# A change to a kernel

A Trainium2 kernel in raw Bass. Each change is traced through the code before it is run; then its result is given, and at the end why.

## The inputs

From the reference program:

~~~python
D_MODEL = 1024
BATCH = 1
SEQ = 1024
DEPTH = 1
DEC_BATCH = 8
DEC_SEQ = 4
PAST_LEN = 8192
PAGE_SIZE = 128
D_CONV = D_MODEL // 2
D_POOL = D_MODEL - D_CONV
D_MIX = D_CONV + D_POOL
CONV_WIDTH = 31
CONV_CTX = CONV_WIDTH - 1
CONV_HEADS = 8
POOL_WINDOWS = (2, 4, 8, 16)
N_POOL_GROUPS = len(POOL_WINDOWS)
POOL_GROUP = D_POOL // N_POOL_GROUPS
POOL_CTX = max(POOL_WINDOWS) - 1
N_MEM = 256
X_HEADS = 4
X_HEAD_DIM = D_MODEL // X_HEADS
D_FF = 4 * D_MODEL
LN_EPS = 1e-5
DN_ALPHA = (2.0 * DEPTH) ** 0.25
DN_BETA = (8.0 * DEPTH) ** -0.25
kernel_name = "hybrid_conv_pool_xattn_decoder_step"
_drawn_inputs = setup_inputs
def setup_inputs(seed: int = 0) -> dict:
    key = jax.random.key(seed)
    ks = iter(jax.random.split(key, 40))
    nrm = lambda shape, scale: jax.random.normal(next(ks), shape, jnp.float32) * scale
    d_in = 2 * D_CONV + D_POOL
    return {
        "x_prompt": nrm((BATCH, SEQ, D_MODEL), 1.0),
        "x_sample": nrm((DEC_BATCH, DEC_SEQ, D_MODEL), 1.0),
        "mem_prompt": nrm((BATCH, N_MEM, D_MODEL), 1.0),
        "cache_mem_k": nrm((DEPTH, DEC_BATCH, N_MEM, X_HEADS, X_HEAD_DIM), 1.0),
        "cache_mem_v": nrm((DEPTH, DEC_BATCH, N_MEM, X_HEADS, X_HEAD_DIM), DN_BETA),
        "state_conv": nrm((DEPTH, DEC_BATCH, CONV_CTX, D_CONV), 0.5),
        "state_pool": nrm((DEPTH, DEC_BATCH, POOL_CTX, D_POOL), 1.0),
        "w_in": nrm((DEPTH, D_MODEL, d_in), D_MODEL ** -0.5),
        "b_in": nrm((DEPTH, d_in), 0.02),
        "conv_w": nrm((DEPTH, CONV_WIDTH, D_CONV), CONV_WIDTH ** -0.5),
        "conv_b": nrm((DEPTH, D_CONV), 0.02),
        "gn_g": 1.0 + nrm((DEPTH, D_CONV), 0.02),
        "gn_b": nrm((DEPTH, D_CONV), 0.02),
        "pool_w": nrm((DEPTH, N_POOL_GROUPS, POOL_GROUP, POOL_GROUP), POOL_GROUP ** -0.5),
        "pool_scale": 1.0 + nrm((DEPTH, D_POOL), 0.1),
        "w_out": nrm((DEPTH, D_MIX, D_MODEL), D_MIX ** -0.5 * DN_BETA),
        "ln1_g": 1.0 + nrm((DEPTH, D_MODEL), 0.02),
        "ln1_b": nrm((DEPTH, D_MODEL), 0.02),
        "xq_w": nrm((DEPTH, D_MODEL, D_MODEL), D_MODEL ** -0.5),
        "xk_w": nrm((DEPTH, D_MODEL, D_MODEL), D_MODEL ** -0.5),
        "xv_w": nrm((DEPTH, D_MODEL, D_MODEL), D_MODEL ** -0.5 * DN_BETA),
        "xo_w": nrm((DEPTH, D_MODEL, D_MODEL), D_MODEL ** -0.5 * DN_BETA),
        "ln2_g": 1.0 + nrm((DEPTH, D_MODEL), 0.02),
        "ln2_b": nrm((DEPTH, D_MODEL), 0.02),
        "w1": nrm((DEPTH, D_MODEL, D_FF), D_MODEL ** -0.5),
        "b1": nrm((DEPTH, D_FF), 0.02),
        "w2": nrm((DEPTH, D_FF, D_MODEL), D_FF ** -0.5 * DN_BETA),
        "b2": nrm((DEPTH, D_MODEL), 0.02),
        "ln3_g": 1.0 + nrm((DEPTH, D_MODEL), 0.02),
        "ln3_b": nrm((DEPTH, D_MODEL), 0.02),
    }
def setup_inputs(seed=0):
    import zlib
    import numpy as np
    out = dict(_drawn_inputs(seed))
    spreads = {}
    factors = {'b_in': 2.689,
     'conv_b': 6.293,
     'gn_g': 21.4,
     'gn_b': 22.128,
     'ln1_g': 2.729,
     'ln1_b': 2.741,
     'ln2_g': 2.706,
     'ln2_b': 2.747,
     'b1': 4.62,
     'b2': 18.826,
     'ln3_g': 7.581,
     'ln3_b': 8.015,
     'pool_scale': 3.84}
    for name, (base, spread) in spreads.items():
        noise = np.random.default_rng([zlib.crc32(name.encode()), seed]).standard_normal(out[name].shape)
        drawn = base * np.exp(spread * noise) if base else spread * noise
        out[name] = __import__('jax').numpy.asarray(drawn.astype(out[name].dtype))
    for name, factor in factors.items():
        out[name] = (out[name] * factor).astype(out[name].dtype)
    return out
~~~

## The kernel

This version passes the check below. Parts that the changes do not touch are left out, as marked.

~~~python
from contextlib import ExitStack
import concourse.bass as bass
from concourse import mybir
P = 128
D = 1024
NB = D // P
TP = 1024
SB, ST = 8, 4
TS = SB * ST
T = TP + TS
D_CONV = 512
CB = D_CONV // P
PB = 4
# ... lines 14 to 16 left out
PCTX = 15
NMEM = 256
HEADS = 4
FF = 4096
FFG = 4
GB = FF // P // FFG
ALPHA = 2.0 ** 0.25
SCALE = 256.0 ** -0.5
EPS = 1e-5
CHUNKS = ((0, 384), (384, 768), (768, 1056))
TILES = tuple(128 * t for t in range(8)) + (T - P,)
NT = len(TILES)
SLAB = NB * P
EXT = TP + CTX
DEXT = ST + CTX
PEXT = TP + PCTX
DPEXT = ST + PCTX
BLK = 2 * T
S_K, S_A, S_P0, S_V, S_P2, S_E1, S_E2, S_XQ, S_XO, S_FF = 0, 8, 16, 18, 26, 28, 32, 36, 44, 52
NSLAB = S_FF + FFG * 2 * GB
# ... lines 37 to 46 left out
SIX = {b: 1 for b in range(6)}
LN_MEAN = {6: 2, 7: 1}
def times(n, banks):
    return {b: n * k for b, k in banks.items()}
LINEAR = (times(4, SIX), (2, 5))
ONE_BANK = ({0: 4, 3: 4}, (0, 3))
ONE_PAIR = (SIX, (2, 5))
# ... lines 54 to 66 stand in the diff
    FREED[_name], FILLED[_name] = dict(_n), dict(_f)
    for _b, _k in _uses.items():
        _n[_b] += _k
        _f[_b] += 0 if _b in _silent else _k
def decoder_step(nc, xT, memT, slabs, pool_w, params, consts, conv_state, pool_state, dec_kv,
# ... lines 72 to 78 left out
    O_XH = BASE
    O_XL = O_XH + NB * T * 4
    O_Q = O_XL + NB * T * 4
    O_W = O_Q + NB * BLK * 4
# ... lines 83 to 86 left out
    O_SMALL = O_CON + NCONST * 4
    def at(name, shape, dt, offset):
        return nc.alloc_sbuf_tensor_at(name, shape, dt, offset=offset)
    xh = at("x_high", [P, NB, T], f32r, O_XH)
    xl = at("x_low", [P, NB, T], f32r, O_XL)
    xf = at("x_full", [P, NB, T], f32, O_XL)
# ... lines 93 to 97 left out
    wh = at("w_high", [P, 2, SLAB], f32r, O_W + 2 * SLAB * 4)
    wl = at("w_low", [P, 2, SLAB], f32r, O_W + 4 * SLAB * 4)
# ... lines 100 to 102 left out
    vh = at("v_high", [P, 2, D], f32r, O_KV + 16384)
    vl = at("v_low", [P, 2, D], f32r, O_KV + 24576)
    vf = at("v_full", [P, 2, D], f32, O_KV + 24576)
    s = at("scratch", [P, 4, T], f32, O_S)
    prob = at("prob", [P, 2, HEADS * NMEM], f32, O_S)
    pth = at("prob_t_high", [P, 2, 4, 2 * P], f32r, O_S + 8192)
    ptl = at("prob_t_low", [P, 2, 4, 2 * P], f32r, O_XH)
    qz = at("dec_q", [P, NB, SB, HEADS * ST], f32, O_XH + 2 * T * 4)
    dkv = at("dec_kv", [P, RING, D], f32, O_XH + 3 * T * 4)
    dprob = at("dec_prob", [HEADS * ST, SB, NMEM], f32, O_S)
# ... lines 113 to 119 stand in the diff
    par = at("params", [P, NPAR], f32, O_PAR)
    con = at("consts", [P, NCONST], f32, O_CON)
    small = at("small", [P, 80], f32, O_SMALL)
    ones = at("ones", [P, 1], f32, O_SMALL + 320)
    poolw = qf[:, CB - 1, BLK - PB * P:BLK]
    inv128, inv64, ident = con[:, 0:P], con[:, P:2 * P], con[:, 2 * P:3 * P]
    def col(name, i=0, n=1):
        c = COLS[name] + i
        return par[:, c:c + n] if isinstance(c, int) else par[:, bass.ds(c, n)]
    ps = [ctx.enter_context(nc.psum_tensor(f"bank{b}", [P, 512], f32)) for b in range(8)]
    sems = {}
    def sem(name):
        if name not in sems:
            sems[name] = ctx.enter_context(nc.semaphore(name))
        return sems[name]
    full = [sem(f"bank_full{b}") for b in range(8)]
    free = [sem(f"bank_free{b}") for b in range(8)]
    split_done, used = sem("split_done"), sem("slab_used")
    class Own:
        def __init__(self, eng, name):
            self.eng, self.sem, self.n = eng, sem(name), 0
        def done(self, ins):
            ins.then_inc(self.sem, 1)
            self.n += 1
            return self.n
        def wait(self, n=None):
            self.eng.wait_ge(self.sem, self.n if n is None else n)
        def link(self, ins):
            self.done(ins)
            self.wait()
# ... lines 150 to 155 left out
    def over_blocks(ap, n=NB):
        return ap.unsqueeze(1).broadcast_to([P, n, ap.shape[-1]])
    def slab_arrived(eng, stage, n, p, c, i, last=2):
        b = 3 * p + c
        if c == last:
            eng.wait_ge(used, n + 1)
        else:
            eng.wait_ge(full[b], FILLED[stage][b] + i + 1)
        return b
# ... lines 165 to 167 left out
    def _(sp):
        def load(n, p):
            sp.dma_start(raw[:, p, :], slabs[bass.ds(n, 1)].rearrange("a p n -> p (a n)")).then_inc(sem(f"raw_in{p}"), 16)
        load(0, 0)
        load(1, 1)
        with sp.Fori(1, (S_XO + 4) // 2) as i:
            for p in range(2):
                sp.wait_ge(split_done, 2 * i + p - 1)
                load(2 * i + p, p)
        sp.wait_ge(sem("x_restored"), 2 * NB)
        for n in range(4 * SB):
            if n >= RING:
                sp.wait_ge(sem("dec_used"), n - RING + 1)
            sp.dma_start(dkv[:, n % RING, :], dec_kv[n]).then_inc(sem(f"dec_in{n % RING}"), 16)
        with sp.Fori((S_XO + 4) // 2, NSLAB // 2) as i:
            for p in range(2):
# ... lines 184 to 190 stand in the diff
        sp.wait_ge(sem("v_out"), 16)
        sp.wait_ge(sem("conv_out"), 32 * CB)
        for g in range(PB):
            sp.wait_ge(sem(f"pool_out{g}"), 32)
    @block.gpsimd
    def _(pool):
        high_done = sem("high_done")
        one = ones[:].broadcast_to([P, SLAB])
        pool.memset(ones[:], 1.0).then_inc(sem("one_set"), 1)
        pool.wait_ge(sem("one_set"), 1)
        def split(n, p, turn):
            pool.wait_ge(sem(f"raw_in{p}"), 16 * (turn + 1))
            if not (isinstance(n, int) and n < 2):
                pool.wait_ge(used, n - 1)
                pool.sem_inc(sem("slot_turned"), 1)
            pool.tensor_tensor(wh[:, p, :], raw[:, p, :], one, ALU.mult).then_inc(high_done, 1)
            pool.wait_ge(high_done, n + 1)
            pool.tensor_tensor(wl[:, p, :], raw[:, p, :], wh[:, p, :].bitcast(f32), ALU.subtract).then_inc(split_done, 1)
        def splits(lo, hi):
            with pool.Fori(lo // 2, hi // 2) as i:
                for p in range(2):
                    split(2 * i + p, p, i)
# ... lines 213 to 218 left out
        pool.memset(qf[:, CB:CB + 2, 0:PCTX], 0.0).then_inc(sem("pad_done"), 1)
        splits(2, 10)
        for i in range(CB):
            split(10 + 2 * i, 0, 5 + i)
            for b in range(6):
                pool.wait_ge(free[b], FREED["A"][b] + i + 1)
            pool.tensor_tensor(qf[:, i, CTX:EXT], s[:, 3, 0:TP], s[:, 2, 0:TP], ALU.mult).then_inc(sem("u_done"), 1)
            pool.tensor_tensor(conv_dec(i)[:, :, CTX:DEXT], by_request(s[:, 3, TP:T]), by_request(s[:, 2, TP:T]),
                               ALU.mult).then_inc(sem("u_done"), 1)
            split(11 + 2 * i, 1, 5 + i)
        splits(18, 28)
        pool.memset(qf[:, CB + 2:CB + 4, 0:PCTX], 0.0).then_inc(sem("pad_done"), 1)
        pool.wait_ge(used, S_E1)
        restore(0)
        restore(1)
        split(28, 0, 14)
# ... lines 235 to 241 stand in the diff
        pool.wait_ge(sem("x_restored"), NB + 3)
        pool.memset(qz[:], 0.0).then_inc(sem("dec_q_zero"), 1)
        pool.wait_ge(sem("dec_q_zero"), 1)
        pool.wait_ge(sem("q_low"), 24)
        for h in range(HEADS):
# ... lines 247 to 253 stand in the diff
            if not (isinstance(n, int) and n == 0):
                pe.wait_ge(free[b], n)
        def product(out, w_high, w_low, x_high, x_low, first, last):
# ... lines 257 to 274 stand in the diff
            return q[:, k, 0, a:z], q[:, k, 1, a:z]
        def mem_parts(k, a, z):
            return mem[:, 0, k, a:z], mem[:, 1, k, a:z]
        def pairs(stage, n0, lo, hi, parts, chunks=CHUNKS, ready=None):
            with pe.Fori(lo, hi) as i:
                for p in range(2):
                    slab(stage, n0 + 2 * i + p, p, i, parts, chunks, ready)
        def first_pair(stage, n0, parts, chunks=CHUNKS, ready=None):
            for p in range(2):
                slab(stage, n0 + p, p, 0, parts, chunks, ready if p == 0 else None)
# ... lines 285 to 294 left out
        with pe.Fori(0, 4) as i:
            for p in range(2):
                pe.wait_ge(split_done, S_V + 2 * i + p + 1)
                for mt in range(2):
# ... lines 299 to 302 left out
                    for k in range(4):
                        w = slice(k * 256, (k + 1) * 256)
                        last = product(ps[b][:, 0:256], mem[:, 0, 4 * p + k, m], mem[:, 1, 4 * p + k, m],
                                       wh[:, p, w], wl[:, p, w], p == 0 and k == 0, p == 1 and k == 3)
                    if mt == 1:
                        last.then_inc(used, 1)
                    elif p == 1:
                        last.then_inc(full[b], 1)
        first_pair("P2", S_P2, x_parts)
        pe.wait_ge(sem("pool_w_in"), 16)
        for g in range(PB):
            pe.wait_ge(sem("delta_done"), 2 * (g + 1))
            for c, (a, z) in enumerate(CHUNKS):
                b = 3 * (g % 2) + c
                take(b, FREED["PM"][b] + g // 2)
                w = poolw[:, g * P:(g + 1) * P]
                zp = min(z, TP)
                last = pe.matmul(ps[b][:, 0:zp - a], w, qf[:, CB + g, PCTX + a:PCTX + zp], start=True, stop=True)
# ... lines 321 to 341 stand in the diff
                o = TILES[t] - CHUNKS[c][0]
                last = pe.transpose(ps[bank][:, o:o + P], tiles[:, t, :], ident)
            last.then_inc(full[bank], 1)
        for i in range(CB):
            pe.wait_ge(sem("conv_kept"), i + 1)
            for c, (a, z) in enumerate(CHUNKS):
                b = 3 * (i % 2) + c
                take(b, FREED["GM"][b] + i // 2)
                pe.matmul(ps[b][:, 0:z - a], inv64, qf[:, i, a:z], start=True, stop=True).then_inc(full[b], 1)
        take(6, FREED["GS"][6])
        for i in range(CB):
            pe.wait_ge(sem("gn_sq"), i + 1)
            for t, t0 in enumerate(TILES):
                o = (i * NT + t) * 2
                last = pe.matmul(ps[6][:, o:o + 2], qf[:, i, T + t0:T + t0 + P], col("half", 0, 2), start=True, stop=True)
        last.then_inc(full[6], 1)
        for i in range(CB):
# ... lines 359 to 392 stand in the diff
                b = 2 * (t % 2) + h // 2
                if h % 2 == 0:
                    take(b, FREED["ATT"][b] + t // 2)
                o = (h % 2) * NMEM
                for k in range(2):
                    f = 2 * h + k
                    tok = slice(t * P, (t + 1) * P)
                    last = product(ps[b][:, o:o + NMEM], q[:, f, 0, tok], q[:, f, 1, tok], kh[:, f, :], kl[:, f, :],
                                   k == 0, k == 1)
                if h % 2 == 1:
                    last.then_inc(full[b], 1)
        def prob_transposes(i, hh):
            for t in range(2):
# ... lines 406 to 408 left out
                for j in range(4):
                    m = (4 * hh + j) * P
                    last = pe.transpose(ps[b][:, j * P:(j + 1) * P], prob[:, t, m:m + P], ident)
                last.then_inc(full[b], 1)
        def values(i, hh):
            pe.wait_ge(sem("prob_t_low"), 2 * (2 * i + hh) + 2)
            for f in range(4):
# ... lines 416 to 418 left out
                for mt in range(2):
                    w = slice((4 * hh + f) * P, (4 * hh + f + 1) * P)
                    j = 2 * (f // 2) + mt
                    last = product(ps[b][:, (f % 2) * 2 * P:(f % 2 + 1) * 2 * P], vh[:, mt, w], vl[:, mt, w],
# ... lines 423 to 438 left out
        ROWS = HEADS * ST
# ... lines 440 to 442 left out
        def dec_scores(n):
            b = n % 4
            take(b, FREED["DEC"][b] + n // 4)
            for k in range(2):
                keys = dec_chunk(2 * n + k)
                for f in range(4):
                    last = pe.matmul(ps[b][0:ROWS, 0:NMEM], qz[:, 4 * k + f, n, :], keys[:, f * NMEM:(f + 1) * NMEM],
                                     start=(k == 0 and f == 0), stop=(k == 1 and f == 3))
                last.then_inc(sem("dec_used"), 1)
        def dec_transposes(n):
# ... lines 453 to 455 left out
            for mt in range(2):
                last = pe.transpose(ps[b][:, mt * ROWS:(mt + 1) * ROWS], dprob[:, n, mt * P:(mt + 1) * P],
                                    ident[0:ROWS, 0:ROWS])
            last.then_inc(sem("dec_pt_full"), 1)
        def dec_values(n):
# ... lines 461 to 464 left out
            for mt in range(2):
                vals = dec_chunk(2 * SB + 2 * n + mt)
                for j in range(2):
                    last = pe.matmul(ps[b + j][0:ROWS, :], dpt[:, n, mt, :], vals[:, j * 512:(j + 1) * 512],
                                     start=(mt == 0), stop=(mt == 1))
                last.then_inc(sem("dec_used"), 1)
        def dec_pick(n):
            pe.wait_ge(sem("dec_o"), 2 * (n + 1))
            for f in range(NB):
                h = f // 2
                last = pe.matmul(ps[2][:, f * TS + n * ST:f * TS + (n + 1) * ST], dout[:, n % 2, f * P:(f + 1) * P],
                                 ident[0:ROWS, h * ST:(h + 1) * ST], start=True, stop=True)
            last.then_inc(sem("dec_picked"), 1)
# ... lines 478 to 485 left out
        take(2, FREED["DEC"][2] + 2)
        for n in range(1, SB):
            dec_values(n)
            dec_pick(n - 1)
# ... lines 490 to 502 stand in the diff
                    pe.wait_ge(sem("hidden_low"), 24 * g + 21)
# ... lines 504 to 514 stand in the diff
        def load(out, in_, name):
            act.dma_start(out, in_).then_inc(sem(name), 16)
        load(memf[:, 1], memT, "mem_in")
        load(par[:], params, "const_in")
        load(con[:], consts, "const_in")
        for b in range(NB):
            load(xf[:, b, :], xT[:, b, :], f"x_in{b}")
        for i in range(CB):
# ... lines 523 to 527 left out
        act.copy(mem[:, 0], memf[:, 1]).then_inc(sem("mem_high"), 1)
# ... lines 529 to 533 left out
            act.copy(xh[:, j, :], xf[:, j, :]).then_inc(sem("x_high"), 1)
# ... lines 535 to 555 left out
        def pool_inputs(stage, n0, g0):
            for p in range(2):
                g = g0 + p
                for c, (a, z) in enumerate(CHUNKS):
                    b = slab_arrived(act, stage, n0 + p, p, c, 0)
                    zp = min(z, TP)
                    ins = act.activation(qf[:, CB + g, PCTX + a:PCTX + zp], ps[b][:, 0:zp - a], ACT.Identity,
                                         bias=col("b_in", 2 * CB + g))
                    if z > TP:
                        own.done(ins)
                        ins = act.activation(pool_dec(g)[:, :, PCTX:DPEXT], by_request(ps[b][:, zp - a:z - a]),
# ... lines 567 to 608 left out
            act.wait_ge(sem("gn_d"), 3 * (i + 1))
# ... lines 610 to 613 left out
        for i in range(CB):
            if i == 3:
                act.wait_ge(full[2], FILLED["GT"][2] + 1)
            src = small[:, 18 * i:18 * (i + 1)].rearrange("p (t g) -> p t g", g=2)
            for g in range(2):
                ins = act.copy(spread[:, i % 3, :, 64 * g:64 * (g + 1)],
# ... lines 620 to 622 left out
                else:
                    own.wait()
                    ins.then_inc(sem("gn_spread_half"), 1)
                    act.wait_ge(sem("gn_spread_half"), i + 1)
                    act.sem_inc(sem("gn_spread"), 1)
        for i in range(CB):
            act.wait_ge(sem("gn_n"), 3 * (i + 1))
            act.activation(qf[:, i, T:2 * T], qf[:, i, 0:T], ACT.Silu, scale=col("gn_g", i), bias=col("gn_b", i))\
                .then_inc(sem("gn_out"), 1)
            act.wait_ge(sem("gn_out"), i + 1)
            act.copy(q[:, i, 0, :], qf[:, i, T:2 * T]).then_inc(sem("mix_high"), 1)
        def ln(n, scr):
            for c, (a, z) in enumerate(CHUNKS):
# ... lines 636 to 658 stand in the diff
                    b = slab_arrived(act, "XQ", S_XQ + 2 * i + p, p, c, i)
                    act.copy(q[:, bass.ds(2 * i + p, 1), 0, a:z], ps[b][:, 0:z - a].unsqueeze(1)).then_inc(sem("q_high"), 1)
        def prob_exp(t):
            act.wait_ge(sem("neg_max"), t + 1)
            for h in range(HEADS):
                b = 2 * (t % 2) + h // 2
                if t >= 2 and h == 0:
                    f = 4 + t % 2
                    act.wait_ge(full[f], FILLED["ATT"][f] + 2 * (t // 2))
                ins = act.activation(prob[:, t % 2, h * NMEM:(h + 1) * NMEM], ps[b][:, (h % 2) * NMEM:(h % 2 + 1) * NMEM],
                                     ACT.Exp, bias=small[:, 8 * (t % 2) + h:8 * (t % 2) + h + 1], scale=SCALE,
                                     accum_out=small[:, 16 + 8 * (t % 2) + h:16 + 8 * (t % 2) + h + 1])
                ins.then_inc(sem("exp_done"), 1)
                if h % 2:
                    act.wait_ge(sem("exp_done"), 4 * t + h + 1)
                    act.sem_inc(free[b], 1)
# ... lines 675 to 706 left out
        def dec_out(n):
# ... lines 708 to 711 left out
            for j in range(2):
                act.copy(dout[:, n % 2, j * 512:(j + 1) * 512], ps[b + j][0:R, :]).then_inc(sem("dec_o"), 1)
            act.wait_ge(sem("dec_o"), 2 * (n + 1))
            for j in range(2):
                act.sem_inc(free[b + j], 1)
        for n in range(SB):
            act.wait_ge(sem("dec_max"), n + 1)
            act.activation(dprob[:, n, :], ps[n % 4][0:R, 0:NMEM], ACT.Exp, bias=small[0:R, 48 + n:49 + n], scale=SCALE,
                           accum_out=small[0:R, 56 + n:57 + n]).then_inc(free[n % 4], 1)
# ... lines 721 to 723 left out
        dec_out(0)
        dec_prob_t(SB - 1)
        for n in range(1, SB):
            dec_out(n)
# ... lines 728 to 734 stand in the diff
                for p in range(2):
                    j = 2 * i + p
                    for c, (a, z) in enumerate(CHUNKS):
                        done = 24 * g + 3 * j + c
                        b = slab_arrived(act, stage, n0 + j, p, c, i)
                        if done >= 6:
                            act.wait_ge(sem("square"), done - 5)
                        act.activation(relu[:, p, a:z], ps[b][:, 0:z - a], ACT.Relu, bias=col("b1", GB * g + j))\
                            .then_inc(free[b], 1)
                        act.wait_ge(sem("square"), done + 1)
                        act.copy(q[:, j, 0, a:z], qf[:, j, T + a:T + z]).then_inc(sem("hidden_high"), 1)
        ln(3, s3)
    @block.vector
    def _(dve):
        own = Own(dve, "dve_own")
        stt, tt, ts = dve.scalar_tensor_tensor, dve.tensor_tensor, dve.tensor_scalar
# ... lines 751 to 753 left out
            dve.wait_ge(sem("x_high"), j + 1)
# ... lines 755 to 779 left out
        def window(g):
# ... lines 781 to 783 left out
            src, sdec = qf[:, CB + g, 0:PEXT], pool_dec(g)
# ... lines 785 to 823 left out
                .then_inc(sem("mix_low"), 1)
        e1 = Own(dve, "e1_sum")
        for j in range(NB):
# ... lines 827 to 829 left out
            m, turn = j % 2, j // 2
# ... lines 831 to 837 left out
        for i in range(CB):
# ... lines 839 to 842 left out
            for c in range(3):
                b = 3 * (i % 2) + c
                dve.wait_ge(free[b], FREED["GM"][b] + i // 2 + 1)
                dve.sem_inc(sem("gn_d"), 1)
        dve.wait_ge(free[6], FREED["GS"][6] + 1)
        dve.reciprocal(small[:, 0:72], small[:, 0:72]).then_inc(sem("gn_rstd"), 1)
        for i in range(CB):
            for c, (a, z) in enumerate(CHUNKS):
                b = 3 * (i % 2) + c
                dve.wait_ge(full[b], FILLED["GT"][b] + i // 2 + 1)
                tt(qf[:, i, a:z], qf[:, i, a:z], ps[b][:, 0:z - a], ALU.mult).then_inc(free[b], 1)
            for c in range(3):
                b = 3 * (i % 2) + c
                dve.wait_ge(free[b], FREED["GT"][b] + i // 2 + 1)
                dve.sem_inc(sem("gn_n"), 1)
        for i in range(CB):
# ... lines 859 to 923 stand in the diff
                    b = 3 * p + c
                    dve.wait_ge(sem("q_high"), 6 * i + 3 * p + c + 1)
                    f = bass.ds(2 * i + p, 1)
                    tt(q[:, f, 1, a:z], ps[b][:, 0:z - a].unsqueeze(1), q[:, f, 0, a:z].bitcast(f32), ALU.subtract)\
                        .then_inc(free[b], 1)
        for b in range(6):
            dve.wait_ge(free[b], FREED["XQ"][b] + 4)
        dve.sem_inc(sem("q_low"), 24)
        def neg_max(t, bank0, heads):
# ... lines 933 to 936 left out
            own.wait()
            ts(small[:, o:o + heads], small[:, o:o + heads], -SCALE, None, ALU.mult).then_inc(sem("neg_max"), 1)
# ... lines 939 to 990 left out
        def dec_max(n):
# ... lines 992 to 994 left out
            ts(c, c, -SCALE, None, ALU.mult).then_inc(sem("dec_max"), 1)
        def dec_norm(n):
            b = n % 4
            dve.wait_ge(free[b], FREED["DEC"][b] + n // 4 + 1)
            own.link(dve.reciprocal(small[0:R, 64 + n:65 + n], small[0:R, 56 + n:57 + n]))
            ts(dprob[:, n, :], dprob[:, n, :], small[0:R, 64 + n:65 + n], None, ALU.mult).then_inc(sem("dec_prob"), 1)
# ... lines 1001 to 1003 left out
                dec_norm(n - 1)
        dec_norm(SB - 1)
        dve.wait_ge(sem("o_high"), 17)
        tt(q[:, :, 1, TP:T], ps[2][:, 0:NMEM].rearrange("p (f n) -> p f n", n=TS), q[:, :, 0, TP:T].bitcast(f32),
# ... lines 1008 to 1032 stand in the diff
                p = j % 2
                for c, (a, z) in enumerate(CHUNKS):
                    done = 24 * g + 3 * j + c
                    dve.wait_ge(free[3 * p + c], FREED[f"W1{g}"][3 * p + c] + j // 2 + 1)
                    full_part = qf[:, j, T + a:T + z]
                    tt(full_part, relu[:, p, a:z], relu[:, p, a:z], ALU.mult).then_inc(sem("square"), 1)
                    dve.wait_ge(sem("hidden_high"), done + 1)
                    tt(q[:, j, 1, a:z], full_part, q[:, j, 0, a:z].bitcast(f32), ALU.subtract).then_inc(sem("hidden_low"), 1)
                if g == 0:
                    own.link(ts(acc[:, j, :], xh[:, j, :].bitcast(f32), ALPHA, col("b2", j), ALU.mult, ALU.add))
                    own.link(stt(acc[:, j, :], xl[:, j, :].bitcast(f32), ALPHA, acc[:, j, :], ALU.mult, ALU.add))
            if g < FFG - 1:
                for j in range(NB):
                    p, i = j % 2, j // 2
                    for c, (a, z) in enumerate(CHUNKS):
                        b = slab_arrived(dve, f"W2{g}", n0 + GB + j, p, c, i)
                        tt(acc[:, j, a:z], acc[:, j, a:z], ps[b][:, 0:z - a], ALU.add).then_inc(free[b], 1)
# ... lines 1050 to 1057 stand in the diff
           ln1_g, ln1_b, xq_w, xk_w, xv_w, xo_w, ln2_g, ln2_b, w1, b1, w2, b2, ln3_g, ln3_b):
    import numpy as np
    import concourse.bacc as bacc
    from concourse import mybir as mb
    from concourse.bass_utils import run_bass_kernel_spmd as run
# ... lines 1063 to 1120 left out
~~~

## The check

Each version is built for the chip and then run in the instruction-level simulator with its race detector on. The run must end, and the outputs must be finite and agree with the reference within bounds. A version can fail by a data race, a semaphore race, a deadlock, NaN or inf, wrong values, a read of memory that it has not written, or a refusal by the build. The simulator fills memory that was never written with NaN and refuses most reads of bytes that still belong to an earlier tile.

## Change 1, to the kernel above

~~~diff
--- before.py
+++ after.py
@@ -54,13 +54,13 @@
 HALVES = (times(4, SIX), (5,))
 STAGES = [("K", *ONE_BANK), ("A", *LINEAR), ("P0", *ONE_PAIR), ("V", {0: 4, 3: 4}, (3,)), ("P2", *ONE_PAIR),
           ("PM", times(2, SIX), ()), ("E1", *HALVES), ("GM", times(2, SIX), ()), ("GS", {6: 1}, ()),
-          ("GT", times(2, SIX), ()), ("E2", *HALVES), ("C1", LN_MEAN, ()), ("S1", {6: 1}, ()), ("T1", SIX, ()),
+          ("GT", times(2, SIX), ()), ("E2", *HALVES), ("C1", LN_MEAN, ()), ("T1", SIX, ()),
           ("XQ", *LINEAR), ("ATT", {0: 4, 1: 4, 2: 4, 3: 4, 4: 8, 5: 8, 6: 8, 7: 8}, ()),
-          ("DEC", {0: 6, 1: 6, 2: 3, 3: 2, 4: 4, 5: 4, 6: 4, 7: 4}, tuple(range(8))), ("XO", *LINEAR), ("C2", LN_MEAN, ()), ("S2", {6: 1}, ()),
+          ("DEC", {0: 6, 1: 6, 2: 3, 3: 2, 4: 4, 5: 4, 6: 4, 7: 4}, tuple(range(8))), ("XO", *LINEAR), ("C2", LN_MEAN, ()),
           ("T2", SIX, ())]
 for _g in range(FFG):
     STAGES += [(f"W1{_g}", *LINEAR), (f"W2{_g}", *LINEAR)]
-STAGES += [("C3", LN_MEAN, ()), ("S3", {6: 1}, ()), ("T3", SIX, ())]
+STAGES += [("C3", LN_MEAN, ()), ("T3", SIX, ())]
 FREED, FILLED = {}, {}
 _n, _f = {b: 0 for b in range(8)}, {b: 0 for b in range(8)}
 for _name, _uses, _silent in STAGES:
@@ -113,7 +113,6 @@
     dpt = at("dec_prob_t", [P, SB, 2, HEADS * ST], f32, O_S + 8192)
     dout = at("dec_out", [HEADS * ST, 2, D], f32, O_XH)
     spread = at("gn_spread", [P, 3, NT, P], f32, O_S)
-    lnspread = at("ln_spread", [P, 2, NT, P], f32, O_Q)
     acc = at("ffn_sum", [P, NB, T], f32, O_KV)
     relu = at("relu", [P, 2, T], f32, O_KV + NB * T * 4)
     s3 = at("ln3_scratch", [P, 4, T], f32, O_XH)
@@ -184,7 +183,7 @@
                 sp.wait_ge(split_done, 2 * i + p - 1)
                 load(2 * i + p, p)
         for c, (a, z) in enumerate(CHUNKS):
-            sp.wait_ge(sem("y_ready"), c + 1)
+            sp.wait_ge(sem("x_norm"), NB * (6 + c + 1))
             sp.dma_start(yT[:, :, a:z], xf[:, :, a:z]).then_inc(sem("y_out"), 16)
         sp.wait_ge(sem("y_out"), 48)
         sp.wait_ge(sem("k_out"), 16)
@@ -235,7 +234,18 @@
         split(29, 1, 14)
         for b in range(2, NB):
             restore(b)
-        splits(30, 46)
+        splits(30, 36)
+        pool.wait_ge(sem("gn_d"), 3 * CB)
+        pool.memset(inv64, 1.0 / D).then_inc(sem("inv_d_set"), 1)
+        splits(36, 38)
+        def ln_low(n):
+            for c, (a, z) in enumerate(CHUNKS):
+                for j in range(NB):
+                    pool.wait_ge(sem("x_norm_high"), NB * (3 * (n - 1) + c) + j + 1)
+                    pool.tensor_tensor(xl[:, j, a:z], xf[:, j, a:z], xh[:, j, a:z].bitcast(f32), ALU.subtract)\
+                        .then_inc(sem("x_norm_low"), 1)
+        ln_low(1)
+        splits(38, 46)
         pool.wait_ge(used, S_XQ + 8)
         for b in range(NB):
             restore(b)
@@ -247,7 +257,9 @@
             part = [q[:, 2 * h:2 * h + 2, j, TP:T].bitcast(f32).rearrange("p f (n t) -> p f n t", n=SB) for j in range(2)]
             pool.tensor_tensor(qz[:, 2 * h:2 * h + 2, :, h * ST:(h + 1) * ST], part[0], part[1], ALU.add)\
                 .then_inc(sem("dec_q"), 1)
-        splits(46, NSLAB)
+        splits(46, S_FF + 2)
+        ln_low(2)
+        splits(S_FF + 2, NSLAB)
     @block.tensor
     def _(pe):
         def take(b, n):
@@ -257,18 +269,32 @@
             pe.matmul(out, w_high, x_high, start=first, stop=False)
             pe.matmul(out, w_high, x_low, start=False, stop=False)
             return pe.matmul(out, w_low, x_high, start=False, stop=last)
-        def slab(stage, n, p, i, parts, chunks=CHUNKS, ready=None):
+        def slab_chunk(stage, p, c, i, parts, a, z, ready, signal):
+            b = 3 * p + c
+            take(b, FREED[stage][b] + i)
+            for k in range(NB):
+                if ready:
+                    ready(c, k)
+                w = slice(k * P, (k + 1) * P)
+                high, low = parts(k, a, z)
+                last = product(ps[b][:, 0:z - a], wh[:, p, w], wl[:, p, w], high, low, k == 0, k == NB - 1)
+            last.then_inc(signal, 1)
+        def slab(stage, n, p, i, parts, chunks=CHUNKS, ready=None, after=None):
             pe.wait_ge(split_done, n + 1)
             for c, (a, z) in enumerate(chunks):
-                b = 3 * p + c
-                take(b, FREED[stage][b] + i)
-                for k in range(NB):
-                    if ready:
-                        ready(c, k)
-                    w = slice(k * P, (k + 1) * P)
-                    high, low = parts(k, a, z)
-                    last = product(ps[b][:, 0:z - a], wh[:, p, w], wl[:, p, w], high, low, k == 0, k == NB - 1)
-                last.then_inc(used if c == len(chunks) - 1 else full[b], 1)
+                slab_chunk(stage, p, c, i, parts, a, z, ready, used if c == len(chunks) - 1 else full[3 * p + c])
+                if after:
+                    after(c)
+        def pair_by_chunks(stage, n0, ready):
+            for c, (a, z) in enumerate(CHUNKS):
+                for p in range(2):
+                    if c == 0:
+                        pe.wait_ge(split_done, n0 + p + 1)
+                    slab_chunk(stage, p, c, 0, x_parts, a, z, ready if p == 0 else None, used if c == 2 else full[3 * p + c])
+        def last_pair(stage, n0, parts, n):
+            slab(stage, n0, 0, 3, parts)
+            slab(stage, n0 + 1, 1, 3, parts, after=lambda c: ln_stats(n, c - 1) if c else None)
+            ln_stats(n, 2)
         def x_parts(k, a, z):
             return xh[:, k, a:z], xl[:, k, a:z]
         def q_parts(k, a, z):
@@ -321,21 +347,22 @@
                 if z > TP:
                     last = pe.matmul(ps[b][:, zp - a:z - a], w, pool_dec(g)[:, :, PCTX:DPEXT], start=True, stop=True)
                 last.then_inc(full[b], 1)
-        def half(stage, n0, k0):
-            with pe.Fori(0, 2) as i:
-                for p in range(2):
-                    pe.wait_ge(split_done, n0 + 2 * i + p + 1)
-                    for m in range(2):
-                        for c, (a, z) in enumerate(CHUNKS):
-                            b = 3 * m + c
-                            take(b, FREED[stage][b] + 2 * i + p)
-                            for k in range(4):
-                                w = slice((m * 4 + k) * P, (m * 4 + k + 1) * P)
-                                last = product(ps[b][:, 0:z - a], wh[:, p, w], wl[:, p, w],
-                                               *q_parts(k0 + k, a, z), k == 0, k == 3)
-                            last.then_inc(used if b == 5 else full[b], 1)
+        def half_slab(stage, n, p, turn, k0, after=None):
+            pe.wait_ge(split_done, n + 1)
+            for m in range(2):
+                for c, (a, z) in enumerate(CHUNKS):
+                    b = 3 * m + c
+                    take(b, FREED[stage][b] + turn)
+                    for k in range(4):
+                        w = slice((m * 4 + k) * P, (m * 4 + k + 1) * P)
+                        last = product(ps[b][:, 0:z - a], wh[:, p, w], wl[:, p, w], *q_parts(k0 + k, a, z), k == 0, k == 3)
+                    last.then_inc(used if b == 5 else full[b], 1)
+                    if after and m == 1:
+                        after(c)
         pe.wait_ge(sem("mix_low"), PB)
-        half("E1", S_E1, CB)
+        with pe.Fori(0, 2) as i:
+            for p in range(2):
+                half_slab("E1", S_E1 + 2 * i + p, p, 2 * i + p, CB)
         def spread_back(stage, bank, i, c, tiles):
             take(bank, FREED[stage][bank] + i)
             for t in range(3 * c, min(3 * c + 3, NT)):
@@ -359,34 +386,36 @@
             pe.wait_ge(sem("gn_spread"), i + 1)
             for c in range(3):
                 spread_back("GT", 3 * (i % 2) + c, i // 2, c, spread[:, i % 3])
-        pe.wait_ge(sem("mix_low"), PB + CB)
-        half("E2", S_E2, 0)
-        def ln_first_mean(n, x0):
+        def ln_pivot(n):
+            pe.wait_ge(sem("ln_y"), n)
             for c, (a, z) in enumerate(CHUNKS):
                 b = 6 + c % 2
                 take(b, FREED[f"C{n}"][b] + c // 2)
-                pe.matmul(ps[b][:, 0:z - a], inv128, x0(a, z), start=True, stop=True).then_inc(full[b], 1)
-        def ln_stats(n, sums, squares):
-            pe.wait_ge(sem("ln_sums"), n)
-            take(6, FREED[f"S{n}"][6])
-            for j, src in enumerate((sums, squares)):
-                for t, t0 in enumerate(TILES):
-                    last = pe.matmul(ps[6][:, j * NT + t:j * NT + t + 1], src[:, t0:t0 + P], col("inv_d"),
-                                     start=True, stop=True)
-            last.then_inc(full[6], 1)
-            pe.wait_ge(sem("ln_spread"), 2 * n)
-            for c in range(3):
-                for j in range(2):
-                    spread_back(f"T{n}", 3 * j + c, 0, c, lnspread[:, j])
-        pe.wait_ge(sem("ln_y"), 8)
-        ln_first_mean(1, lambda a, z: xf[:, 0, a:z])
-        ln_stats(1, s[:, 0, :], s[:, 1, :])
+                pe.matmul(ps[b][:, 0:z - a], inv128, xf[:, 0, a:z], start=True, stop=True).then_inc(full[b], 1)
+        def ln_stats(n, c):
+            a, z = CHUNKS[c]
+            src = s3 if n == 3 else s
+            pe.wait_ge(sem("inv_d_set"), 1)
+            pe.wait_ge(sem("ln_d7"), 3 * (n - 1) + c + 1)
+            take(c, FREED[f"T{n}"][c])
+            pe.matmul(ps[c][:, 0:z - a], inv64, src[:, 0, a:z], start=True, stop=False)
+            pe.matmul(ps[c][:, 0:z - a], inv64, xf[:, NB - 1, a:z], start=False, stop=True).then_inc(full[c], 1)
+            pe.wait_ge(sem("ln_sq7"), 3 * (n - 1) + c + 1)
+            take(3 + c, FREED[f"T{n}"][3 + c])
+            pe.matmul(ps[3 + c][:, 0:z - a], inv64, src[:, 1, a:z], start=True, stop=False)
+            pe.matmul(ps[3 + c][:, 0:z - a], inv64, src[:, 3, a:z], start=False, stop=True).then_inc(full[3 + c], 1)
+        pe.wait_ge(sem("mix_low"), PB + CB)
+        half_slab("E2", S_E2, 0, 0, 0)
+        ln_pivot(1)
+        half_slab("E2", S_E2 + 1, 1, 1, 0)
+        half_slab("E2", S_E2 + 2, 0, 2, 0)
+        half_slab("E2", S_E2 + 3, 1, 3, 0, after=lambda c: ln_stats(1, c - 1) if c else None)
+        ln_stats(1, 2)
         def x_normed(n):
             def ready(c, k):
-                if k == 0:
-                    pe.wait_ge(sem("x_norm_low"), 3 * (n - 1) + c + 1)
+                pe.wait_ge(sem("x_norm_low"), NB * (3 * (n - 1) + c) + k + 1)
             return ready
-        first_pair("XQ", S_XQ, x_parts, ready=x_normed(1))
+        pair_by_chunks("XQ", S_XQ, x_normed(1))
         pairs("XQ", S_XQ, 1, 4, x_parts)
         def scores(t):
             for h in range(HEADS):
@@ -490,13 +519,15 @@
         dec_pick(SB - 1)
         pe.wait_ge(sem("o_low"), 2 * 8 + 1)
         first_pair("XO", S_XO, q_parts)
-        pe.wait_ge(sem("ln_y"), 9)
-        ln_first_mean(2, lambda a, z: xf[:, 0, a:z])
-        pairs("XO", S_XO, 1, 4, q_parts)
-        ln_stats(2, s[:, 0, :], s[:, 1, :])
+        ln_pivot(2)
+        pairs("XO", S_XO, 1, 3, q_parts)
+        last_pair("XO", S_XO + 6, q_parts, 2)
         for g in range(FFG):
             n0 = S_FF + g * 2 * GB
-            first_pair(f"W1{g}", n0, x_parts, ready=x_normed(2) if g == 0 else None)
+            if g == 0:
+                pair_by_chunks("W10", n0, x_normed(2))
+            else:
+                first_pair(f"W1{g}", n0, x_parts)
             pairs(f"W1{g}", n0, 1, 4, x_parts)
             def hidden_ready(c, k, g=g):
                 if k == 0:
@@ -504,11 +535,12 @@
                 if k == NB - 1:
                     pe.wait_ge(sem("hidden_low"), 24 * g + 21 + c + 1)
             first_pair(f"W2{g}", n0 + GB, q_parts, ready=hidden_ready)
-            if g == FFG - 1:
-                pe.wait_ge(sem("ln_y"), 10)
-                ln_first_mean(3, lambda a, z: xf[:, 0, a:z])
-            pairs(f"W2{g}", n0 + GB, 1, 4, q_parts)
-        ln_stats(3, s3[:, 0, :], s3[:, 1, :])
+            if g < FFG - 1:
+                pairs(f"W2{g}", n0 + GB, 1, 4, q_parts)
+            else:
+                ln_pivot(3)
+                pairs(f"W2{g}", n0 + GB, 1, 3, q_parts)
+                last_pair(f"W2{g}", n0 + GB + 6, q_parts, 3)
     @block.scalar
     def _(act):
         own = Own(act, "act_own")
@@ -636,23 +668,47 @@
                 b = 6 + c % 2
                 act.wait_ge(full[b], FILLED[f"C{n}"][b] + c // 2 + 1)
                 act.copy(scr[:, 2, a:z], ps[b][:, 0:z - a]).then_inc(free[b], 1)
-            for j in range(NB):
-                act.wait_ge(sem("ln_d"), NB * (n - 1) + j + 1)
+            for j in range(NB - 1):
+                act.wait_ge(sem("ln_d"), (NB - 1) * (n - 1) + j + 1)
                 if j:
-                    act.wait_ge(sem("ln_sq_used"), NB * (n - 1) + j)
+                    act.wait_ge(sem("ln_sq_used"), (NB - 1) * (n - 1) + j)
                 act.activation(scr[:, 3, :], xf[:, j, :], ACT.Square).then_inc(sem("ln_sq"), 1)
-            act.wait_ge(sem("ln_var"), n)
-            act.activation(small[:, 0:NT], small[:, 32:32 + NT], ACT.Sqrt, bias=col("eps")).then_inc(sem("ln_std"), 1)
-            act.wait_ge(sem("ln_e"), n)
-            for j in range(2):
-                act.copy(lnspread[:, j], small[:, 16 * j + 48:16 * j + 48 + NT].unsqueeze(2).broadcast_to([P, NT, P]))\
-                    .then_inc(sem("ln_spread"), 1)
-        def x_high(n):
-            for c, (a, z) in enumerate(CHUNKS):
-                act.wait_ge(sem("x_norm"), NB * (3 * (n - 1) + c + 1))
-                act.copy(xh[:, :, a:z], xf[:, :, a:z]).then_inc(sem("x_norm_high"), 1)
+            act.wait_ge(sem("ln_sq_used"), (NB - 1) * n)
+            def square(c):
+                a, z = CHUNKS[c]
+                act.wait_ge(sem("ln_d7"), 3 * (n - 1) + c + 1)
+                act.activation(scr[:, 3, a:z], xf[:, NB - 1, a:z], ACT.Square).then_inc(sem("ln_sq7"), 1)
+            def mean_square(c):
+                a, z = CHUNKS[c]
+                act.wait_ge(full[c], FILLED[f"T{n}"][c] + 1)
+                act.activation(scr[:, 0, a:z], ps[c][:, 0:z - a], ACT.Square).then_inc(sem("ln_mean_sq"), 1)
+            def std(c):
+                a, z = CHUNKS[c]
+                act.wait_ge(sem("ln_var"), 3 * (n - 1) + c + 1)
+                act.activation(scr[:, 2, a:z], scr[:, 2, a:z], ACT.Sqrt, bias=col("eps")).then_inc(sem("ln_std"), 1)
+            def affine(c, half):
+                a, z = CHUNKS[c]
+                act.wait_ge(sem("ln_scaled"), 2 * (3 * (n - 1) + c) + half + 1)
+                for j in range(4 * half, 4 * half + 5):
+                    if j < 4 * half + 4:
+                        act.activation(xf[:, j, a:z], xf[:, j, a:z], ACT.Identity, scale=col(f"ln{n}_g", j),
+                                       bias=col(f"ln{n}_b", j)).then_inc(sem("x_norm"), 1)
+                    if j > 4 * half and n < 3:
+                        act.wait_ge(sem("x_norm"), NB * (3 * (n - 1) + c) + j)
+                        act.copy(xh[:, j - 1, a:z], xf[:, j - 1, a:z]).then_inc(sem("x_norm_high"), 1)
+            square(0)
+            square(1)
+            mean_square(0)
+            std(0)
+            square(2)
+            for c in range(3):
+                if c < 2:
+                    mean_square(c + 1)
+                affine(c, 0)
+                if c < 2:
+                    std(c + 1)
+                affine(c, 1)
         ln(1, s)
-        x_high(1)
         with act.Fori(0, 4) as i:
             for p in range(2):
                 for c, (a, z) in enumerate(CHUNKS):
@@ -728,7 +784,6 @@
         act.wait_ge(sem("dec_picked"), SB)
         act.copy(q[:, :, 0, TP:T], ps[2][:, 0:NMEM].rearrange("p (f n) -> p f n", n=TS)).then_inc(sem("o_high"), 1)
         ln(2, s)
-        x_high(2)
         for g in range(FFG):
             stage, n0 = f"W1{g}", S_FF + g * 2 * GB
             for i in range(GB // 2):
@@ -859,65 +914,96 @@
             dve.wait_ge(sem("mix_high"), PB + i + 1)
             tt(q[:, i, 1, :], qf[:, i, T:2 * T], q[:, i, 0, :].bitcast(f32), ALU.subtract).then_inc(sem("mix_low"), 1)
         def ln_block(n, scr, j):
+            k = (NB - 1) * (n - 1) + j + 1
             if j == 0:
-                for b, k in LN_MEAN.items():
-                    dve.wait_ge(free[b], FREED[f"C{n}"][b] + k)
+                for b, uses in LN_MEAN.items():
+                    dve.wait_ge(free[b], FREED[f"C{n}"][b] + uses)
             tt(xf[:, j, :], xf[:, j, :], scr[:, 2, :], ALU.subtract).then_inc(sem("ln_d"), 1)
-            dve.wait_ge(sem("ln_d"), NB * (n - 1) + j + 1)
+            dve.wait_ge(sem("ln_d"), k)
             if j == 0:
                 own.done(dve.tensor_copy(scr[:, 0, :], xf[:, j, :]))
             else:
                 own.done(tt(scr[:, 0, :], scr[:, 0, :], xf[:, j, :], ALU.add))
-            dve.wait_ge(sem("ln_sq"), NB * (n - 1) + j + 1)
+            dve.wait_ge(sem("ln_sq"), k)
             own.wait()
             if j == 0:
                 ins = dve.tensor_copy(scr[:, 1, :], scr[:, 3, :])
             else:
                 ins = tt(scr[:, 1, :], scr[:, 1, :], scr[:, 3, :], ALU.add)
             ins.then_inc(sem("ln_sq_used"), 1)
-            dve.wait_ge(sem("ln_sq_used"), NB * (n - 1) + j + 1)
-        def ln_finish(n, out=None):
-            dve.sem_inc(sem("ln_sums"), 1)
-            dve.wait_ge(full[6], FILLED[f"S{n}"][6] + 1)
-            mean, var, rstd, shift = (small[:, o:o + NT] for o in (16, 32, 48, 64))
-            own.link(dve.tensor_copy(mean, ps[6][:, 0:NT]))
-            own.link(tt(var, mean, mean, ALU.mult))
-            tt(var, ps[6][:, NT:2 * NT], var, ALU.subtract).then_inc(free[6], 1)
-            dve.wait_ge(free[6], FREED[f"S{n}"][6] + 1)
-            dve.sem_inc(sem("ln_var"), 1)
-            dve.wait_ge(sem("ln_std"), n)
-            own.link(dve.reciprocal(rstd, small[:, 0:NT]))
-            stt(shift, mean, -1.0, rstd, ALU.mult, ALU.mult).then_inc(sem("ln_e"), 1)
-            for c, (a, z) in enumerate(CHUNKS):
-                for j, op in enumerate((ALU.mult, ALU.add)):
-                    b = 3 * j + c
-                    dve.wait_ge(full[b], FILLED[f"T{n}"][b] + 1)
-                    tt(xf[:, :, a:z], xf[:, :, a:z], over_blocks(ps[b][:, 0:z - a]), op).then_inc(free[b], 1)
-                    dve.wait_ge(free[b], FREED[f"T{n}"][b] + 1)
-                for j in range(NB):
-                    ts(xf[:, j, a:z], xf[:, j, a:z], col(f"ln{n}_g", j), col(f"ln{n}_b", j), ALU.mult, ALU.add)\
-                        .then_inc(sem("x_norm"), 1)
-                if out:
-                    dve.wait_ge(sem("x_norm"), NB * (3 * (n - 1) + c + 1))
-                    dve.sem_inc(sem("y_ready"), 1)
-                else:
-                    dve.wait_ge(sem("x_norm_high"), 3 * (n - 1) + c + 1)
-                    tt(xl[:, :, a:z], xf[:, :, a:z], xh[:, :, a:z].bitcast(f32), ALU.subtract).then_inc(sem("x_norm_low"), 1)
-        for j in range(NB):
-            m, turn = j % 2, j // 2
-            for c, (a, z) in enumerate(CHUNKS):
-                b = 3 * m + c
-                if b == 5:
-                    dve.wait_ge(used, S_E2 + turn + 1)
-                else:
-                    dve.wait_ge(full[b], FILLED["E2"][b] + turn + 1)
-                tt(xf[:, j, a:z], xf[:, j, a:z], ps[b][:, 0:z - a], ALU.add).then_inc(free[b], 1)
-            for c in range(3):
-                dve.wait_ge(free[3 * m + c], FREED["E2"][3 * m + c] + turn + 1)
-            dve.sem_inc(sem("ln_y"), 1)
-        for j in range(NB):
-            ln_block(1, s, j)
-        ln_finish(1)
+            dve.wait_ge(sem("ln_sq_used"), k)
+        def ln_last(n, scr, join):
+            i0 = 3 * (n - 1)
+            def pivoted(c):
+                a, z = CHUNKS[c]
+                join(c, a, z)
+                tt(xf[:, NB - 1, a:z], xf[:, NB - 1, a:z], scr[:, 2, a:z], ALU.subtract).then_inc(sem("ln_d7"), 1)
+            def variance(c):
+                a, z = CHUNKS[c]
+                dve.wait_ge(full[3 + c], FILLED[f"T{n}"][3 + c] + 1)
+                dve.wait_ge(sem("ln_mean_sq"), i0 + c + 1)
+                dve.wait_ge(sem("ln_d7"), i0 + c + 1)
+                tt(scr[:, 2, a:z], ps[3 + c][:, 0:z - a], scr[:, 0, a:z], ALU.subtract).then_inc(free[3 + c], 1)
+                dve.wait_ge(free[3 + c], FREED[f"T{n}"][3 + c] + 1)
+                dve.sem_inc(sem("ln_var"), 1)
+            def centre(c):
+                a, z = CHUNKS[c]
+                dve.wait_ge(full[c], FILLED[f"T{n}"][c] + 1)
+                for h in range(2):
+                    x4 = xf[:, 4 * h:4 * h + 4, a:z]
+                    ins = tt(x4, x4, over_blocks(ps[c][:, 0:z - a], 4), ALU.subtract)
+                    if h == 0:
+                        own.done(ins)
+                    else:
+                        ins.then_inc(free[c], 1)
+            def scale(c):
+                a, z = CHUNKS[c]
+                dve.wait_ge(sem("ln_std"), i0 + c + 1)
+                own.link(dve.reciprocal(scr[:, 2, a:z], scr[:, 2, a:z]))
+                dve.wait_ge(free[c], FREED[f"T{n}"][c] + 1)
+                for h in range(2):
+                    x4 = xf[:, 4 * h:4 * h + 4, a:z]
+                    tt(x4, x4, over_blocks(scr[:, 2, a:z], 4), ALU.mult).then_inc(sem("ln_scaled"), 1)
+            pivoted(0)
+            pivoted(1)
+            variance(0)
+            centre(0)
+            pivoted(2)
+            scale(0)
+            for c in range(1, 3):
+                variance(c)
+                centre(c)
+                scale(c)
+        def joins(arrived, freed, n, scr, add):
+            def join(j, c, a, z):
+                b = arrived(j, c)
+                add(j, c, a, z, ps[b][:, 0:z - a]).then_inc(free[b], 1)
+                return b
+            for j in range(NB - 1):
+                for c, (a, z) in enumerate(CHUNKS):
+                    join(j, c, a, z)
+                for c in range(3):
+                    b = 3 * (j % 2) + c
+                    dve.wait_ge(free[b], freed[b] + j // 2 + 1)
+                if j == 0:
+                    dve.sem_inc(sem("ln_y"), 1)
+                if j == 2:
+                    ln_block(n, scr, 0)
+                    ln_block(n, scr, 1)
+                if j >= 2:
+                    ln_block(n, scr, j)
+            def join_last(c, a, z):
+                b = join(NB - 1, c, a, z)
+                dve.wait_ge(free[b], freed[b] + (NB - 1) // 2 + 1)
+            ln_last(n, scr, join_last)
+        def e2_arrived(j, c):
+            b = 3 * (j % 2) + c
+            if b == 5:
+                dve.wait_ge(used, S_E2 + j // 2 + 1)
+            else:
+                dve.wait_ge(full[b], FILLED["E2"][b] + j // 2 + 1)
+            return b
+        joins(e2_arrived, FREED["E2"], 1, s, lambda j, c, a, z, y: tt(xf[:, j, a:z], xf[:, j, a:z], y, ALU.add))
         with dve.Fori(0, 4) as i:
             for p in range(2):
                 for c, (a, z) in enumerate(CHUNKS):
@@ -1008,25 +1094,8 @@
            ALU.subtract).then_inc(free[2], 1)
         dve.wait_ge(free[2], FREED["DEC"][2] + 3)
         dve.sem_inc(sem("o_low"), 1)
-        def joins(stage, n0, j, add):
-            p, i = j % 2, j // 2
-            for c, (a, z) in enumerate(CHUNKS):
-                b = slab_arrived(dve, stage, n0 + j, p, c, i)
-                add(j, c, a, z, ps[b][:, 0:z - a]).then_inc(free[b], 1)
-            for c in range(3):
-                dve.wait_ge(free[3 * p + c], FREED[stage][3 * p + c] + i + 1)
-            if j == 0:
-                dve.sem_inc(sem("ln_y"), 1)
-        def joins_with_norm(stage, n0, n, scr, add):
-            for j in range(NB):
-                joins(stage, n0, j, add)
-                if j == 2:
-                    ln_block(n, scr, 0)
-                    ln_block(n, scr, 1)
-                if j >= 2:
-                    ln_block(n, scr, j)
-        joins_with_norm("XO", S_XO, 2, s, lambda j, c, a, z, y: stt(xf[:, j, a:z], xf[:, j, a:z], ALPHA, y, ALU.mult, ALU.add))
-        ln_finish(2)
+        joins(lambda j, c: slab_arrived(dve, "XO", S_XO + j, j % 2, c, j // 2), FREED["XO"], 2, s,
+              lambda j, c, a, z, y: stt(xf[:, j, a:z], xf[:, j, a:z], ALPHA, y, ALU.mult, ALU.add))
         for g in range(FFG):
             n0 = S_FF + g * 2 * GB
             for j in range(GB):
@@ -1050,8 +1119,8 @@
                 for b in range(6):
                     dve.wait_ge(free[b], FREED[f"W2{g}"][b] + 4)
             else:
-                joins_with_norm(f"W2{g}", n0 + GB, 3, s3, lambda j, c, a, z, y: tt(xf[:, j, a:z], acc[:, j, a:z], y, ALU.add))
-        ln_finish(3, True)
+                joins(lambda j, c: slab_arrived(dve, f"W2{g}", n0 + GB + j, j % 2, c, j // 2), FREED[f"W2{g}"], 3, s3,
+                      lambda j, c, a, z, y: tt(xf[:, j, a:z], acc[:, j, a:z], y, ALU.add))
     ctx.close()
 def kernel(x_prompt, x_sample, mem_prompt, cache_mem_k, cache_mem_v, state_conv, state_pool,
            w_in, b_in, conv_w, conv_b, gn_g, gn_b, pool_w, pool_scale, w_out,
~~~

### Trace

1. Hunks in order.
 - STAGES: S1/S2/S3 go, so bank 6 is used only by C{n}. T{n} still uses banks 0 to 5 once each.
 - `lnspread` goes; SP waits on `x_norm` instead of `y_ready`.
 - Pool: memset of `inv64`, new `ln_low(1)` and `ln_low(2)`, splits cut at 36, 38 and 54.
 - PE: `slab_chunk`, `pair_by_chunks`, `last_pair`, `half_slab`, `ln_pivot`, per-chunk `ln_stats`; waits on `ln_d7`, `ln_sq7`, `inv_d_set`; per-block `x_norm_low`.
 - ACT: seven squares, then square/mean_square/std/affine per chunk.
 - DVE: `ln_block` counts by 7, `ln_last`, shared `joins`.

2. Stage counts. `ln_stats(n, c)` increments `full[c]` and `full[3 + c]` once each; T{n} has no silent bank, so `FILLED["T"][b] + 1` is right for bank 5 too. Frees: `centre` increments `free[c]` once (only at h = 1), `variance` increments `free[3 + c]` once. That gives one per bank, as SIX says. C{n}: chunks 0 and 2 on bank 6, chunk 1 on bank 7, each freed by ACT's copy. The counts agree with the table.

3. `inv64` overwritten: can a GM matmul still read it? Pool waits `gn_d >= 12`. DVE increments it only after `free[b]` of GM, for all four i and three banks, so every printed GM matmul has completed. PE waits `inv_d_set` before use. Other reads in omitted lines cannot be seen. 1/1024 over 128 partitions, applied to the sum of blocks 0..6 and then to block 7, gives the mean over 1024.

4. `ln_pivot(1)`, now between E2 slabs 0 and 1. PE waits `ln_y >= 1`; DVE raises it after j = 0 and the frees of banks 0..2. Slab 0 supplies j = 0 (m = 0), so no later slab is needed. Could `xf[:, 0]` be changed under the pivot matmul? `ln_block(.., 0)` waits for bank 6 twice and bank 7 once, freed after the matmuls. `ln_y` values 1, 2, 3 match n.

5. `ln_block` counts: k = 7(n-1)+j+1; first 1, then 7 at j = 6, next norm 8..14, last 21. ACT uses the same base. `scr[:, 3]` is rewritten for j > 0 after `ln_sq_used`, and `square(c)` after `ln_sq_used >= 7n`.

6. Last slab of E2, PE order after banks 0..2: bank 3, bank 4, stats 0, bank 5 (inc `used`), stats 1, stats 2. Can stats 0 block the DVE?
 - Stats 0 needs `ln_d7 >= 1`: `pivoted(0)` needs only full[3].
 - It takes bank 0, freed at j = 6, and bank 3, freed by `join_last(0)`.
 - It needs `ln_sq7 >= 1`: ACT `square(0)` follows `ln_d7`.
 - DVE `pivoted(1)` needs full[4], already issued.
 - `variance(0)` and `centre(0)` need stats 0 and `mean_square(0)`; ACT's `square(1)` ahead of that needs `ln_d7 >= 2`, already available.
 - `pivoted(2)` needs `used >= 36`, issued after stats 0.
 No cycle.

7. First trip, c = 0: ACT runs `mean_square(1)` (stats 1 needs `ln_sq7 >= 2`, done), `affine(0, 0)` (ln_scaled 1), `std(1)` (ln_var 2), `affine(0, 1)`. DVE's `scale(1)` waits ln_std 2, which ACT reaches since `scale(0)` raised ln_scaled to 2. Then `mean_square(2)` precedes `affine(1, 0)`, so `variance(2)` is fed; `affine(2, 1)` waits ln_scaled 6. These counts close.

8. Scratch reuse within a chunk. `scr[:, 0]` is overwritten by `mean_square` after `full[c]`, set by the second matmul, which comes after the one that read `scr[:, 0]`. `scr[:, 2]` is overwritten by `variance` after `ln_d7`, so the pivot subtraction has finished. `reciprocal` is in place after `ln_std`, and `own.link` covers its read. The h = 0 centre is covered by the same own count and h = 1 by `free[c]`, so `scale` reads settled data. The Trainium skill warns, on the Vector engine page, that same-engine read-after-write needs a semaphore; each one here has it.

9. Bank collision. ACT squares `ps[c]` and DVE `centre(c)` reads it too. The Trainium skill's PSUM page makes even two reads of one bank × quadrant a collision. `variance(c)` precedes `centre(c)` and waits `dve.wait_ge(sem("ln_mean_sq"), i0 + c + 1)`, so ACT has finished. `free[c]` therefore covers both readers before XQ or W10 takes the bank.

10. `centre(c)` overwrites `xf[:, 7]`: are its readers done? `full[c]` covers the PE read; `full[3 + c]` was waited earlier and follows `ln_sq7`, covering ACT's square.

11. Affine indices. Half 0: blocks 0..3 written, copies 0..3, waits `x_norm` base+1..base+4. Half 1: blocks 4..7, copies to `x_norm` base+8. `x_norm_high` gets 8 per chunk; Pool waits 8(3(n-1)+c)+j+1. For n = 3 no copies run; x_norm reaches 56, 64, 72, exactly SP's `NB * (6 + c + 1)`. ACT is strict FIFO, and the increments are on the activations.

12. Pool queue order. Split 35 needs `used >= 34`; E2 slabs 32 and 33 reach it. Split 37 needs 36, all of E2, whose last slab increments `used` without Pool help. Then `ln_low(1)` awaits ACT. PE's XQ pair needs split_done 38, already given. Second time: split 53 needs `used >= 52`, XO's end, then `ln_low(2)`; W10's first pair needs 54. SP loads are two ahead. No deadlock.

13. xl aliases xf and is now written by Pool. PE waits each k: values 1..24, then 25..48. p = 1 follows p = 0 in the same chunk. Does DVE read `xl` in the g = 0 acc lines without a Pool wait? It waits `free[3 * p + c]` of W10, raised by ACT after a product whose `ready` saw all eight xl blocks in that chunk; for j = 0 that covers three chunks. `restore` after `used >= S_XQ + 8` is ordered through PE likewise.

14. `pair_by_chunks` writes banks 0, 3, 1, 4, 2, 5 and depends on no XQ or W10 frees. `used` rises to n0+1 at p = 0, c = 2 and n0+2 next, so `slab_arrived` and Pool's slot reuse hold. The first taker of each bank waits for its T free.

15. `last_pair` for XO and W23: slabs n0+6 and n0+7, turn 3; j = 7 uses banks 3..5; `join_last` waits `freed[b] + 4`. `s3` lies on xh, whose last printed readers are W13 and the g = 0 acc lines, both earlier.

16. Operand rules: `variance` and `centre` have one PSUM input each; Pool touches SBUF only; chunks are at most 384 fp32, within a bank. Removing `small` and `lnspread` leaves no printed reader of either norm use.

17. Forecast: no fault on the printed lines. The riskiest access is DVE's `centre(c)` on the bank ACT squares, closed by the `ln_mean_sq` wait. The Pool-written `xl` is next, closed by the PE chain. Remaining doubt lies in omitted lines and the many interleaved waits.

Verdict before the run: it passes the check (chance of passing: 85 in 100).

### Result

The version passed the check.

## Why change 1 passed

A near version deadlocked:

~~~text
DeadlockException: Deadlock detected!
simulate(): machine quiescent with 17 timeline(s) still parked — deadlock:
  core 0 I-10210: parked on SemWait { wait: SyncWait { sync_type: semaphore, id: 116, ant_name: Some("split_done"), wait_mode: sem_ge_reg, wait_value: None, wait_reg: Some("SP_tmp_92") }, receive_overhead_ns: 0 }
  core 0 I-2085: parked on SemWait { wait: SyncWait { sync_type: semaphore, id: 141, ant_name: Some("inv_d_set"), wait_mode: sem_ge_imm, wait_value: Some(1), wait_reg: None }, receive_overhead_ns: 12 }
[cut]
~~~

From that version to this one:

~~~diff
--- before.py
+++ after.py
@@ -235,5 +235,8 @@
         for b in range(2, NB):
             restore(b)
-        splits(30, 38)
+        splits(30, 36)
+        pool.wait_ge(sem("gn_d"), 3 * CB)
+        pool.memset(inv64, 1.0 / D).then_inc(sem("inv_d_set"), 1)
+        splits(36, 38)
         def ln_low(n):
             for c, (a, z) in enumerate(CHUNKS):
@@ -242,6 +245,4 @@
                     pool.tensor_tensor(xl[:, j, a:z], xf[:, j, a:z], xh[:, j, a:z].bitcast(f32), ALU.subtract)\
                         .then_inc(sem("x_norm_low"), 1)
-        pool.wait_ge(free[7], FREED["E2"][7])
-        pool.memset(inv64, 1.0 / D).then_inc(sem("inv_d_set"), 1)
         ln_low(1)
         splits(38, 46)
~~~

The weakest place was the last E2 slab, 35. Within it `half_slab(..., after=...)` calls `ln_stats(1, 0)` after bank 4 and before bank 5, and only bank 5 raises `used` to 36. `ln_stats` begins with `pe.wait_ge(sem("inv_d_set"), 1)`.

In the near version Pool ran `splits(30, 38)` before its memset. Split 37 executes `pool.wait_ge(used, n - 1)`, that is `used >= 36`. PE waited for the memset and Pool for PE's bank 5: a cycle.

The message shows the wait on `inv_d_set` >= 1, and an SP wait on `split_done`, which had stopped rising. Pool's own wait is in the cut part, so its being the one on `used` is likely.

The passing version runs `splits(30, 36)`. Its highest wait is `used >= 34` in split 35, met by slabs 32 and 33, which make no `ln_stats` call. Then comes `gn_d >= 12`, which needs nothing from E2's last slab, then `pool.memset(inv64, 1.0 / D).then_inc(sem("inv_d_set"), 1)`. Splits 36 and 37 follow.

The deciding rule comes from the code: each engine's queue holds later work behind a blocked wait, so the memset must stand ahead of any Pool wait needing `used` 36.

On a chip. No chip run of this version is shown, and a pass in the simulator leaves that open.

The trace in hindsight. The forecast was right, but its argument at the deciding place was wrong. Step 12 is false: "whose last slab increments `used` without Pool help". Slab 35 passes `ln_stats(1, 0)`, which needs Pool's `inv_d_set`, before bank 5 raises `used` to 36. Step 12 holds the right numbers (34, 36) but never places the memset between them; step 6 lists what stats 0 needs and omits `inv_d_set`, so its cycle test was incomplete.

Step 1 is false in "bank 6 is used only by C{n}": GS, ATT and DEC also use it.

The recounted values of steps 5, 7, 11, 13 and 15 hold. Steps 3, 13 and 16 rest on printed readers only; the pass settles those doubts for the simulator.

To carry over. When one engine's one-time setup feeds a wait placed inside another engine's last slab, list every wait ahead of the setup on its own queue and check that none needs an increment issued after that inner wait.
